# A change to a kernel

A Trainium2 kernel in raw Bass. Each change is traced through the code before it is run; then its result is given, and at the end why.

## The inputs

From the reference program:

~~~python
D_MODEL = 1024
BATCH = 1
SEQ = 256
DEPTH = 2
HEAD_DIM = 64
MOBA_HEADS = D_MODEL // (2 * HEAD_DIM)
MOBA_BLOCK = 256
MOBA_TOPK = 3
NSA_HEADS = D_MODEL // (2 * HEAD_DIM)
NSA_KV_GROUPS = 2
NSA_HEADS_PER_GROUP = NSA_HEADS // NSA_KV_GROUPS
NSA_CMP_BLOCK = 32
NSA_CMP_STRIDE = 16
NSA_CMP_HIDDEN = 256
NSA_SLC_BLOCK = 64
NSA_TOPN = 16
NSA_WINDOW = 512
NSA_FORCE_SCORE = 1e6
FOX_HEADS = D_MODEL // HEAD_DIM
D_FF = 4 * D_MODEL
REL_BUCKETS = 32
REL_MAX_DISTANCE = 1024
QUERY_BLOCK = 128
SEQ_ALIGN = MOBA_BLOCK
RMS_EPS = 1e-5
NEG_INF = -1e30
MOBA_W = MOBA_HEADS * HEAD_DIM
NSA_W = NSA_HEADS * HEAD_DIM
NSA_KV_W = NSA_KV_GROUPS * HEAD_DIM
EVEN_SPLITS = (MOBA_W, MOBA_W, MOBA_W, NSA_W) + (NSA_KV_W,) * 6 + (3 * NSA_HEADS,)
EVEN_IN = sum(EVEN_SPLITS)
FOX_W = FOX_HEADS * HEAD_DIM
ODD_SPLITS = (FOX_W, FOX_W, FOX_W, FOX_HEADS)
ODD_IN = sum(ODD_SPLITS)
N_BIAS_HEADS = MOBA_HEADS + NSA_HEADS
DEPTH_2 = 1
ATTN_HEADS = 8
ATTN_QK_DIM = 32
Q_BLOCK = 128
def setup_inputs(seed=0):
    out = dict(first_inputs(seed))
    for name, value in second_inputs(seed + 1).items():
        if name != "x":
            out[name + "_2"] = value
    return out
def setup_inputs(seed=0):
    import zlib
    import numpy as np
    out = dict(_drawn_inputs(seed))
    spreads = {}
    factors = {'mix_norm': 3.726,
     'cmp_pos_k': 7.781,
     'lambda_q1_2': 8.0,
     'lambda_k1_2': 8.0,
     'lambda_q2_2': 3.782,
     'lambda_k2_2': 34.928,
     'attn_subln_g_2': 2.985,
     'conv_b_2': 3.722,
     'ffn2_post_g_2': 3.587}
    for name, (base, spread) in spreads.items():
        noise = np.random.default_rng([zlib.crc32(name.encode()), seed]).standard_normal(out[name].shape)
        drawn = base * np.exp(spread * noise) if base else spread * noise
        out[name] = __import__('jax').numpy.asarray(drawn.astype(out[name].dtype))
    for name, factor in factors.items():
        out[name] = (out[name] * factor).astype(out[name].dtype)
    return out
~~~

## The kernel

This version passes the check below. Parts that the changes do not touch are left out, as marked.

~~~python
from contextlib import ExitStack
import numpy as np
import concourse.bass as bass
from concourse import mybir
F32 = mybir.dt.float32
F32R = mybir.dt.float32r
BF16 = mybir.dt.bfloat16
ALU = mybir.AluOpType
ACT = mybir.ActivationFunctionType
AX = mybir.AxisListType.X
NEG = -1e30
D = 1024
KT = 8
# ... lines 14 to 25 left out
        for runs in ntiles:
# ... lines 27 to 167 left out
    def wait_ge(self, sem, value):
        if self.met.get(sem.name, 0) < value:
            self.met[sem.name] = value
            self.g.wait_ge(sem, value)
    def wait(self, token):
        if token:
            self.wait_ge(*token)
    def link(self, ins):
        ins.then_inc(self.step, 1)
        self.n += 1
    def settle(self):
        if self.n:
            self.wait_ge(self.step, self.n)
class Gemm:
    def __init__(self, name, kind, nt, nk, per, drain, kmajor=0, after=2, fixed=(), wide=False):
        self.name, self.kind, self.nt, self.nk, self.per = name, kind, nt, nk, per
        self.drain, self.kmajor, self.after, self.fixed = drain, kmajor, after, fixed
        self.blocks, self.events = [], []
        self.bank, self.free, self.end, self.out, self.lows = {}, {}, {}, {}, {}
        self.lowered = name in ("up0", "up1", "gate1", "gate2")
        order = []
        if kind == "cols":
            n0 = 0
            if per == 2 * nk:
                n0 = kmajor or 2
                order += [(n, k, n // 2, 2 * k + n if name == "r" else n % 2 * nk + k) for k in range(nk) for n in range(n0)]
            elif kmajor:
                n0 = kmajor
                order += [(n, k, (k * n0 + n) // per, (k * n0 + n) % per) for k in range(nk) for n in range(n0)]
            elif per == nk:
                order += [(n, k, n, k) for n in range(2) for k in range(nk - 1)]
                order += [(n, nk - 1, n, nk - 1) for n in range(2)]
                n0 = 2
            for n in range(n0, nt):
                for k in range(nk):
                    at = n * nk + k
                    order.append((n, k, at // per, at % per))
            shared = kmajor if wide else 6 if drain == "pg" else nt
            self.tiles = [(n, n + 1) for n in range(0, shared, 2)] + [(n,) for n in range(shared, nt)]
        elif kind == "toks":
            order = [(0, k, k // per, k % per) for k in range(nk)]
            self.tiles = [(), ()]
        elif kind == "line":
            order = [(0, k, k // per, k % per) for k in range(nk)]
            self.tiles = [()]
        else:
            self.tiles = [()]
        self.order, self.wide = order, wide
        self.chunks = 1 + max((o[2] for o in order), default=-1)
    def unit(self, n):
        return next((u for u, tiles in enumerate(self.tiles) if n in tiles), 0)
    def split(self, n):
        return self.wide and len(self.tiles[self.unit(n)]) == 1
    def done(self, j):
        return self.out[self.unit(2 * j + 1)]
def gemms():
# ... lines 224 to 230 stand in the diff
        Gemm("kc", "small", 1, 0, 0, "ev_dve"), Gemm("vc", "small", 1, 0, 0, "ev_dve"),
        Gemm("ev0", "toks", 512, 8, 4, "ev_act"),
        Gemm("cs0", "small", 1, 0, 0, "ev_dve"), Gemm("cs1", "small", 1, 0, 0, "ev_dve"),
        Gemm("ev1", "toks", 280, 8, 4, "ev_act"),
        Gemm("even", "attention", 0, 0, 0, ""),
        Gemm("eo", "cols", 8, 8, 16, "h_eo", fixed=(3, 4), wide=True),
        Gemm("up0", "cols", FF, 8, 16, "ev_dve", wide=True),
        Gemm("down0", "cols", 8, FF, 16, "ev_dve", wide=True),
        Gemm("on", "line", 16, 8, 8, "ev_dve"),
        Gemm("oq", "cols", 8, 8, 16, "ev_dve", wide=True), Gemm("turn1", "small", 1, 0, 0, "ev_dve"),
        Gemm("ok", "cols", 8, 8, 16, "ev_dve", wide=True),
        Gemm("ov0", "toks", 512, 8, 4, "ev_act"), Gemm("ov1", "toks", 512, 8, 4, "ev_act"),
        Gemm("odd", "attention", 0, 0, 0, ""),
        Gemm("oo", "cols", 8, 8, 16, "h_oo", fixed=(3, 4), wide=True),
        Gemm("up1", "cols", FF, 8, 16, "ev_dve", wide=True),
        Gemm("down1", "cols", 8, FF, 16, "ev_dve", wide=True),
        Gemm("gate1", "cols", 2 * F2, 8, 16, "ev_dve", wide=True), Gemm("ffn1", "cols", 8, F2, 11, "pg"),
        Gemm("mu", "cols", 12, 8, 16, "ev_dve", kmajor=4, after=6, fixed=(3, 4)), Gemm("mz", "cols", 8, 8, 16, "ev_dve"),
        Gemm("mn", "line", 16, 8, 8, "ev_dve"),
        Gemm("mq", "cols", 4, 8, 16, "ev_dve"), Gemm("turn2", "small", 1, 0, 0, "ev_dve"),
        Gemm("mk", "cols", 4, 8, 16, "ev_dve"),
        Gemm("xt0", "small", 1, 0, 0, "ev_dve"), Gemm("xt1", "small", 1, 0, 0, "ev_dve"),
        Gemm("xt2", "small", 1, 0, 0, "ev_dve"), Gemm("xt3", "small", 1, 0, 0, "ev_dve"),
        Gemm("cb0", "small", 1, 0, 0, "ev_act"), Gemm("cb1", "small", 1, 0, 0, "ev_act"),
        Gemm("mv", "toks", 512, 8, 4, "ev_act"),
        Gemm("mixer", "attention", 0, 0, 0, ""),
        Gemm("mo", "cols", 8, 12, 16, "pg", kmajor=4, fixed=(3, 4, 0, 1, 2)),
        Gemm("gate2", "cols", 2 * F2, 8, 16, "ev_dve", kmajor=4, after=6, fixed=(5, 6, 0, 1, 2, 3, 4), wide=True),
        Gemm("ffn2", "cols", 8, F2, 11, "pg"),
# ... lines 260 to 266 stand in the diff
            G.free = dict(last)
            last.update(after[G.name])
            continue
        for p in range(len(G.tiles)):
            b = G.fixed[p] if p < len(G.fixed) else RING[ring % len(RING)]
            ring += p >= len(G.fixed)
            G.bank[p], G.free[p] = b, last.get(b)
            drained[G.drain] += len(G.tiles[p]) if G.drain == "pg" else 1
            G.out[p] = (S[G.drain], drained[G.drain])
# ... lines 276 to 284 left out
        for i, (n, k, c, at) in enumerate(G.order):
            left_chunk[c], left_pair[pair(n)] = i, i
        seen = set()
        G.first = chunk
        for i, (n, k, c, at) in enumerate(G.order):
# ... lines 290 to 301 left out
                    G.events.append(("pair", p))
        early = [("pair", p) for p, tiles in enumerate(G.tiles) if tiles[0] < G.after] if G.kind == "cols" else [("pair", 0)]
        at = G.events.index(early[-1])
        late = G.events[at + 1:]
        G.events = [x for x in G.events[:at] if x not in early]
        G.events += [("after", max(i for kind, i in G.events if kind == "chunk"))] + early + late
        chunk += G.chunks
    ends.sort()
# ... lines 310 to 316 stand in the diff
        "table tp v0 v1 w0 w1 w2 wt x0 x1 x2 x3 xh xl y1 yd yn zero zs").split()
def build(nc, wstream, cdram, vdram, xdram, scratch, out):
    chunks = plan()
    widths = [sum(p[4] for p in c) for c in chunks]
    starts = np.concatenate([[0], np.cumsum([128 * w for w in widths])]).tolist()
    ctx = ExitStack()
    with ctx:
        S = {n: ctx.enter_context(nc.semaphore("s_" + n)) for n in SEMS}
        products = gemms()
        G = {p.name: p for p in products}
        end_of = count(products, S, {
            "even": {3: (S["mx"], 22), 4: (S["mx"], 22), 0: (S["ol"], 7), 1: (S["ol"], 8), 2: (S["mx"], 24), 5: (S["pt"], 12), 6: (S["ptd"], 12)},
            "odd": {3: (S["mx"], 38), 4: (S["mx"], 38), 0: (S["ol"], 8 + 7), 1: (S["ol"], 8 + 8), 2: (S["mx"], 40), 5: (S["pt"], 20), 6: (S["ptd"], 20)},
# ... lines 330 to 334 left out
        def place(name, n, dt=F32, at=None):
            size = n * (2 if dt == BF16 else 4)
            if at is None:
                o = top[0]
                top[0] += (size + 31) // 32 * 32
                assert top[0] <= nc.sbuf_usable_end, (name, top[0])
            else:
                o = at[0]
                at[0] += (size + 31) // 32 * 32
                assert at[0] <= at[1], (name, at)
            return nc.alloc_sbuf_tensor_at(name, [128, n], dt, offset=o)
# ... lines 346 to 366 left out
        ACC = place("acc", T)
# ... lines 368 to 374 left out
        EPS = place("eps", 2)
        CQ = place("cq", 144)
# ... lines 377 to 384 left out
        TF = [place(f"tf{i}", 512, at=f_at) for i in range(4)]
        SG = [place(f"sg{i}", T, at=f_at) for i in range(2)]
        TMP = [place(f"tmp{i}", 512) for i in range(2)]
        def mid():
            return [top[0], nc.sbuf_usable_end]
        def over(hi):
            return [ah_at + 1024 * hi, ah_at + 1024 * FF], [al_at + 1024 * hi, al_at + 1024 * FF]
        ra, rl, m = *over(KT), mid()
        e_qm, e_km, e_qn = (place(n, 4 * T, at=ra) for n in ("e_qm", "e_km", "e_qn"))
        e_ks = place("e_ks", 2 * T, at=ra)
        late = [ra[0], ra[0] + 16 * T]
        e_r = place("e_r", 4 * T, at=ra)
        e_bt = place("e_bt", 16 * 256, at=rl)
        e_v = [place(f"e_v{i}", 792, at=m) for i in range(2)]
        e_blkh = place("e_blkh", 2 * 480, F32R, at=rl)
        e_blkl = place("e_blkl", 2 * 480, F32R, at=rl)
        e_hz = place("e_hz", 256, at=late)
        e_hs = [place("e_hs", 256, at=late), SMALL[:, 256:512]]
        e_ht = place("e_ht", 2 * 30, at=ra)
        e_hr = place("e_hr", 2 * 256, at=ra)
        e_kc = place("e_kc", 32, at=ra)
        e_vc = place("e_vc", 128, at=ra)
        e_pc = place("e_pc", 512, at=late)
        e_ptc = [place(f"e_ptc{i}", 256, at=ra) for i in range(2)]
        ra, rl, m = *over(KT + 4), mid()
        o_q = place("o_q", 8 * T, at=ra)
        o_k = place("o_k", 8 * T, at=rl)
        o_v = [place("o_v0", D, at=ra), place("o_v1", D, at=rl)]
        o_bt = [place("o_bt0", 8 * T, at=ra), place("o_bt1", 8 * T, at=rl)]
        o_lf = place("o_lf", 32, at=m)
        o_ln = place("o_ln", 32, at=m)
        (ra, rl), m = over(12), mid()
        ra = [ra[0], ah_at + 1024 * (F2 + 2)]
        U = place("m_u", 12 * 259, at=rl)
        m_k = place("m_k", 4 * T, at=rl)
        m_cbt = place("m_cbt", 2 * 384, at=rl)
# ... lines 421 to 432 left out
        Y = nc.alloc_sbuf_tensor_at("y", [128, KT * T], F32, offset=ah_at + 1024 * (F2 + 2))
        PS = [ctx.enter_context(nc.psum_tensor(f"ps{i}", [128, 512], F32)) for i in range(8)]
# ... lines 435 to 472 left out
        def hi_to(e, c):
            while e.split < min(c + 1, len(chunks)):
# ... lines 475 to 480 left out
                e.g.activation(WH[i % HLN][:, 0:w], RAW[i % RAWN][:, 0:w], ACT.Copy).then_inc(S["hi"], 1)
        def hi_part(e, c, x):
# ... lines 483 to 487 left out
            ins = e.g.activation(WH[c % HLN][:, s], RAW[c % RAWN][:, s], ACT.Copy)
# ... lines 489 to 511 left out
        def act_gemm(e, p, after=None, drain=None, ahead=2, first=None):
# ... lines 513 to 522 left out
        def dve_gemm(e, p, behind, after=None, drain=None, ahead=2, first=None, between=None, tight=0):
# ... lines 524 to 536 left out
        def pe_chunk(e, c, at=0):
            e.wait_ge(S["lo"], stream_no(c, at))
            return WH[c % HLN], WL[c % HLN]
        def pe_cols(e, p, ks, xb, ready, after=None, part=slice(None)):
# ... lines 541 to 544 left out
            for n, k, c, at, fresh, signals in p.blocks[part]:
                b = p.bank[p.unit(n)]
# ... lines 547 to 567 left out
        def pe_toks(e, p, ready):
            w = p.nt
            for _, k, c, at, fresh, signals in p.blocks:
                wh, wl = pe_chunk(e, c, at)
                ready(e, k)
                rh, rl = wh[:, at * w:at * w + w], wl[:, at * w:at * w + w]
                for tb in range(2):
                    if k == 0:
                        e.wait(p.free[tb])
                    o = PS[p.bank[tb]][:, 0:w]
# ... lines 578 to 580 left out
                    ins = e.g.matmul(o, XH[:, s], rl, start=False, stop=k == KT - 1)
                    if signals and tb == 1:
                        ins.then_inc(S["gemm"], 1)
        def pe_narrow(e, p, ready, after=None):
# ... lines 585 to 602 left out
        def act_split(e, n, k):
            e.wait_ge(S["d_v"], 16)
            if n == 4:
                e.wait_ge(S["const"], 2)
            e.g.activation(XH[:, tile(k)], H[:, tile(k)], ACT.Copy, scale=gain(n, k)).then_inc(S["xh"], 1)
        def act_square(e, n, k):
            for i in range(sums_of(n)):
                mth = (k + i) % 2
                q = SQ[:, mth * T:mth * T + T] if k else (ACC, ACC2)[i][:, :]
                if sums_of(n) == 2 and k >= 2:
                    e.wait_ge(S["acc"], acc_no(n, k - 1, 1 - i))
                elif k >= 3:
                    e.wait_ge(S["acc"], acc_no(n, k - 2))
# ... lines 616 to 620 left out
        def dve_split(e, n, k):
            e.wait_ge(S["d_v"], 16)
# ... lines 623 to 625 left out
        def pool_sum(e, n, k):
            for i in range(sums_of(n)):
                mth = (k + i) % 2
                e.wait_ge(S["sq"], sq_no(n, k, i))
                if k > 1:
                    e.wait_ge(S["acc"], acc_no(n, k - 1, i))
                acc = (ACC, ACC2)[i][:, :]
                e.g.tensor_tensor(acc, acc, SQ[:, mth * T:mth * T + T], ALU.add).then_inc(S["acc"], 1)
# ... lines 634 to 636 left out
        def pe_finish(n, free, toks=True):
            def f(e):
                for t in free:
                    e.wait(t)
                e.wait_ge(S["d_c"], 16)
                if n > 4:
                    e.wait_ge(S["ysum"], n - 4)
                else:
                    e.wait_ge(S["acc"], acc_no(n, KT - 1, sums_of(n) - 1))
# ... lines 646 to 659 left out
        def rsqrt_sums(e, w, eps, no):
            e.wait_ge(S["eps"], 1)
            e.g.activation(RB[:, 0:w], PS[MISC][:, 0:w], ACT.Ln,
                           bias=EPS[:, 0:1] if eps == 1e-5 else EPS[:, 1:2]).then_inc(S["rl"], 1)
            e.wait_ge(S["rl"], no)
# ... lines 665 to 675 left out
        def dve_finish(n, eps, toks=True, then=None):
            def f(e):
                w = norm_width(n, toks)
                a, b = RT[:, 0:w], RT[:, T + 2:T + 2 + w]
                e.wait_ge(S["rl"], ln_no(n))
# ... lines 681 to 687 left out
        def act_finish(n, eps, toks=True):
            def f(e):
                w = norm_width(n, toks)
                e.wait_ge(S["nrm"], n + 1)
                rsqrt_sums(e, w, eps, ln_no(n)).then_inc(S["ry"], 1)
# ... lines 693 to 699 left out
        def dve_to(p, dst, n, by=None):
            def drain(e, u):
# ... lines 702 to 708 left out
                if p.split(tiles[0]):
# ... lines 710 to 712 left out
                    e.g.tensor_tensor(dst[:, s], tf[:, 0:T], tf[:, T:2 * T], ALU.add).then_inc(S["ev_dve"], 1)
                else:
                    e.g.tensor_tensor(two(dst[:, s]), src, r, ALU.mult).then_inc(S["ev_dve"], 1)
            return drain
        def act_low(e, p, u, o):
            e.wait_ge(*p.end[u])
            e.g.activation(o, PS[p.bank[u]][:, T:2 * T], ACT.Copy).then_inc(S["low"], 1)
        def dve_high(e, p, u, o):
            e.wait_ge(S["low"], p.lows[u])
            return e.g.tensor_tensor(o, PS[p.bank[u]][:, 0:T], o, ALU.add)
        def act_toks(p, dst, lo, n):
            def drain(e, tb):
                e.wait_ge(*p.end[tb])
                e.wait_ge(S["r"], n + 1)
                e.g.activation(dst[tb][:, lo:lo + p.nt], PS[p.bank[tb]][:, 0:p.nt], ACT.Copy,
                               scale=rt(tb)).then_inc(S["ev_act"], 1)
            return drain
        class Attention:
# ... lines 731 to 733 left out
            def bank(self, i):
# ... lines 735 to 745 left out
        def turned(j):
            return (S["ptd" if j % 2 else "pt"], j // 2 + 1) if j < 40 else (S["pt"], j - 20 + 1)
# ... lines 748 to 755 left out
        def act_exp_biased(e, A, i):
            p = PB[i % 4]
            e.wait_ge(S["mx"], A.base + i + 1)
            e.g.activation(p[:, 0:128], p[:, 0:128], ACT.Exp, scale=-1.0, bias=nm(i)[:, 0:1], accum_out=sm(i)[:, 0:1])
            e.g.activation(p[:, 128:384], p[:, 128:384], ACT.Exp, scale=-1.0, bias=nm(i)[:, 1:2],
                           accum_out=sm(i)[:, 1:2]).then_inc(S["ex"], 1)
        def dve_max_biased(e, A, i, first, second):
            b, p = A.bank(i), PB[i % 4]
# ... lines 764 to 769 left out
        def act_turned(e, A, q):
# ... lines 771 to 774 left out
            e.g.activation(PT[j % 3][:, :], PS[A.turn_bank(q)][:, 0:384], ACT.Copy).then_inc(S["pt"], 1)
        def dve_max(e, A, i, last=True):
            b = A.bank(i)
# ... lines 778 to 786 left out
        def dve_turned(e, A, q):
# ... lines 788 to 791 left out
            e.g.tensor_copy(PT[j % 3][:, :], PS[A.turn_bank(q)][:, 0:384]).then_inc(S["ptd"], 1)
        def dve_reciprocal(e, A, q):
            e.wait_ge(S["ex"], A.base + q + 1)
            e.g.reciprocal(rs(q), sm(q)).then_inc(S["iv"], 1)
        def pool_weigh(e, A, q, no, gate=None):
            p, r = PB[q % 4], rs(q)
            e.wait_ge(S["iv"], no + 1)
# ... lines 799 to 801 left out
        def act_out(e, dst, src, pv, base):
            e.wait_ge(S["pv"], pv)
            e.g.activation(AH[:, tile(dst)], src, ACT.Copy).then_inc(S["oh"], 1)
# ... lines 805 to 811 left out
        def sp_begin(e):
# ... lines 813 to 818 left out
            e.g.dma_start(C[:, :], cdram).then_inc(S["d_c"], 16)
        def act_begin(e):
            e.g.dma_start(V[:, :], vdram).then_inc(S["d_v"], 16)
            for i, s in enumerate(quarters):
                e.g.dma_start(H[:, s], xdram[:, s]).then_inc(S[f"x{i}"], 16)
            e.g.preload_act_table_set("natural_log_exp_and_others")
            e.split = 2
            for k in range(KT):
                if k % 2 == 0:
                    s = quarters[k // 2]
                    e.wait_ge(S[f"q{k // 2}"], 16)
                    e.g.activation(WH[0][:, s], RAW[0][:, s], ACT.Copy).then_inc(S["hi"], 1)
# ... lines 831 to 835 left out
            for i, s in enumerate(halves):
                e.wait_ge(S[f"v{i}"], 16)
                e.g.activation(WH[1][:, s], RAW[1][:, s], ACT.Copy).then_inc(S["hi"], 1)
# ... lines 839 to 851 left out
        def pool_begin(e):
            e.g.memset(EPS[:, 0:1], 1e-5)
            e.g.memset(EPS[:, 1:2], 1e-6).then_inc(S["eps"], 1)
            pool_norm(e, 0)
            e.wait_ge(S["d_c"], 16)
# ... lines 857 to 865 left out
            ins.then_inc(S["const"], 1)
            e.wait_ge(S["d_v"], 16)
            e.g.tensor_tensor(g12[:, :], v_("final"), v_("f1pre"), ALU.mult).then_inc(S["const"], 1)
        EVEN = Attention(0, 24, (3, 4, MISC, 2), (5, 6), 0)
        def spread_bias(e, half):
            e.wait_ge(S["d_scr"], 16)
# ... lines 872 to 875 left out
        def sp_even(e):
# ... lines 877 to 879 left out
            for name in ("cmpk", "cmpv", "qn", "ks", "ev0"):
# ... lines 881 to 886 left out
        blk = [TMP[0], TF[3]]
        btv = e_bt[:, :].rearrange("p (h s) -> p h s", h=16)
        def pool_even(e):
            e.wait_ge(S["er"], 1)
            for i in range(2):
                pos = v_("posk" if i == 0 else "posv")
                for g in range(2):
                    bv = blk[i][:, 0:480].rearrange("p (m n) -> p m n", m=16)[:, :, g * 15:g * 15 + 15]
                    s = 2 * i + g
                    win = e_r[:, s * T:s * T + T]
                    wap = bass.AP(win.tensor, win.offset, [list(win.ap[0]), [2, 16], [16, 15]])
                    ins = e.g.tensor_tensor(bv, wap, pos.unsqueeze(2).broadcast_to([128, 16, 15]), ALU.add)
                ins.then_inc(S["blk"], 1)
            e.g.memset(e_hr[:, :], 0.0).then_inc(S["zero"], 1)
            e.wait_ge(S["blkl"], 2)
# ... lines 902 to 907 stand in the diff
                pool_weigh(e, EVEN, i, i, even_gate(i))
            pool_norm(e, 1)
        def act_even(e):
            def behind_norm(e):
                act_finish(0, 1e-5)(e)
                hi_to(e, G["qm"].first + 3)
                e.wait(G["r"].out[0])
                src = two(TF[2][:, :])
                for g in range(2):
                    ps = slice(64 * g, 64 * g + 64)
                    e.g.activation(erv[0:64, :, g, :], src[ps, :, :], ACT.Copy)
                    ins = e.g.activation(erv[64:128, :, g, 0:T - 1], src[ps, :, 1:T], ACT.Copy)
                ins.then_inc(S["er"], 1)
            act_gemm(e, G["r"])
            act_gemm(e, G["qm"], after=behind_norm)
            for i in range(2):
                sl = slice(i * 480, i * 480 + 480)
                e.wait_ge(S["blk"], i + 1)
                e.g.activation(e_blkh[:, sl], blk[i][:, 0:480], ACT.Copy).then_inc(S["blkh"], 1)
            e.wait_ge(S["row"], 1)
            row = TMP[1][0:16, 0:384]
            e.g.dma_start(bass.AP(scratch.tensor, 0, [[16 * 385, 16], [385, 16], [1, 384]]),
                          bass.AP(row.tensor, row.offset, [list(row.ap[0]), [0, 16], [1, 384]])).then_inc(S["d_scr"], 16)
            act_gemm(e, G["km"])
            for i, name in enumerate(("cmpk", "cmpv")):
                p = G[name]
                act_gemm(e, p)
# ... lines 935 to 941 stand in the diff
            spread_bias(e, 0)
            act_gemm(e, G["ev0"], drain=act_toks(G["ev0"], e_v, 0, 0))
            for tb in range(2):
                e.wait_ge(S["pcx"], tb + 1)
                e.g.activation(pcv[:, tb, :, 0:15], pcv[:, tb, :, 0:15], ACT.Exp).then_inc(S["pce"], 1)
            A = EVEN
            for i in range(A.n + 4):
                if i == 2:
# ... lines 950 to 952 left out
                    for tb in range(2):
                        gz = e_v[tb][:, 768:792]
                        e.wait_ge(*G["ev1"].out[tb])
                        e.g.activation(gz, gz, ACT.Exp, scale=-1.0).then_inc(S["gz"], 1)
# ... lines 957 to 965 left out
            act_gemm(e, G["eo"], drain=act_residual(S["h_eo"], 1))
# ... lines 967 to 977 left out
        def dve_residual(p, ready, n):
            def drain(e, k):
                h, ps = H[:, tile(k)], PS[p.bank[k]]
# ... lines 981 to 992 left out
        def dve_even(e):
            def first_norm(e):
# ... lines 995 to 997 left out
                e.g.tensor_tensor(two(TF[2][:, :]), two(PS[p.bank[0]][:, :]), rbx(2), ALU.mult).then_inc(S["ev_dve"], 1)
# ... lines 999 to 1004 left out
            dve_gemm(e, G["qm"], 1, first=first_norm, drain=dve_to(G["qm"], e_qm, 0, by=1),
                     between=table_row)
            for i in range(2):
                sl = slice(i * 480, i * 480 + 480)
                e.wait_ge(S["blkh"], i + 1)
                e.g.tensor_tensor(e_blkl[:, sl], blk[i][:, 0:480], f32(e_blkh[:, sl]), ALU.subtract).then_inc(S["blkl"], 1)
            lo_to(e, G["cmpk"].first + 1)
            dve_gemm(e, G["km"], 1, drain=dve_to(G["km"], e_km, 0), between=lambda e, c: lo_to(e, G["cmpv"].first))
# ... lines 1013 to 1025 stand in the diff
            e.wait_ge(*p.end[0])
            e.g.tensor_copy(e_ht[:, :], o[:, 0:60])
            e.wait_ge(S["zero"], 1)
            for jb in range(2):
                for g in range(2):
                    srcv = o[:, 64 + jb * 30 + g * 15:64 + jb * 30 + g * 15 + 15]
                    ins = e.g.tensor_copy(hrv[:, jb, g, :, 0:15], srcv.unsqueeze(1).broadcast_to([128, 4, 15]))
            ins.then_inc(S["ev_dve"], 1)
            dve_gemm(e, G["ks"], 0, drain=dve_to(G["ks"], e_ks, 0))
            for name, dst, n in (("kc", e_kc, 15), ("vc", e_vc, 128)):
                p = G[name]
                e.wait_ge(*p.end[0])
                e.g.tensor_copy(dst[:, 0:n], PS[p.bank[0]][:, 0:n]).then_inc(S["ev_dve"], 1)
# ... lines 1039 to 1041 left out
            e.wait_ge(S["bt1"], 128)
            for tb in range(2):
                n = 7 if tb == 0 else 15
                for g in range(2):
                    p = G[f"cs{g}"]
                    e.wait_ge(*p.end[0])
                    ov = PS[p.bank[0]][:, tb * 60:tb * 60 + 60].rearrange("p (h n) -> p h n", h=4)
# ... lines 1049 to 1051 left out
                    if tb:
                        ins.then_inc(S["ev_dve"], 1)
# ... lines 1054 to 1065 left out
            for i in range(A.n + 5):
# ... lines 1067 to 1072 left out
                if i == 12:
                    e.wait_ge(S["pcm"], 1)
                    e.g.tensor_copy(e_ptc[0][:, :], PS[0][:, 0:256])
                    e.g.tensor_copy(e_ptc[1][:, :], PS[0][:, 256:512]).then_inc(S["ptc"], 1)
# ... lines 1077 to 1087 left out
            dve_gemm(e, G["eo"], 1, drain=dve_residual(G["eo"], S["h_eo"], 1), between=behind_chunk(1))
        def dve_even_gates(e, tb):
# ... lines 1090 to 1093 left out
            e.g.reciprocal(gz, gz).then_inc(S["gated"], 1)
# ... lines 1095 to 1097 left out
            e.link(e.g.reciprocal(ss, ss))
            e.settle()
            e.wait_ge(S["gated"], tb + 1)
# ... lines 1101 to 1113 left out
        def pe_even(e):
# ... lines 1115 to 1121 left out
            for i, name in enumerate(("cmpk", "cmpv")):
                p = G[name]
                o = PS[p.bank[0]][0:30, 0:256]
                e.wait(p.free[0])
                e.wait_ge(S["blkl"], i + 1)
# ... lines 1127 to 1137 left out
            o = PS[p.bank[0]]
            e.wait(p.free[0])
            e.wait(G["cmpv"].out[0])
            for i in range(2):
                for jb in range(2):
                    c = 64 * i + 30 * jb
                    ins = e.g.transpose(o[:, c:c + 30], e_hs[i][0:30, jb * 128:jb * 128 + 128], c_("ident")[0:30, 0:30])
# ... lines 1145 to 1149 left out
            for g in range(2):
                for jb in range(2):
                    ins = e.g.matmul(PS[p.bank[0]][64 * g:64 * g + 64, 0:15], v_("w2k", 64 * jb, 64),
# ... lines 1153 to 1156 left out
            for g in range(2):
                for jb in range(2):
                    ins = e.g.matmul(PS[p.bank[0]][:, g * 64:g * 64 + 64],
# ... lines 1160 to 1164 left out
            for g in range(2):
                p = G[f"cs{g}"]
                o = PS[p.bank[0]]
# ... lines 1168 to 1260 left out
        def act_mlp(e, l):
            p, n = G[f"up{l}"], 1 + 2 * l
            def turn(pair):
                e.wait_ge(S["sqr"], a_no(l, pair))
                e.g.activation(AH[:, pair * 512:pair * 512 + 512], TF[pair % 4][:, :], ACT.Copy).then_inc(S["ah"], 1)
# ... lines 1266 to 1269 left out
            def drain(e, u):
                pair = u // 2
                if pair >= 4:
                    e.wait_ge(S["al"], a_no(l, pair - 4))
# ... lines 1274 to 1286 left out
        def dve_mlp(e, l):
            p, d, n = G[f"up{l}"], G[f"down{l}"], 1 + 2 * l
            def turn(pair):
                s = slice(pair * 512, pair * 512 + 512)
                e.wait_ge(S["ah"], a_no(l, pair))
                e.g.tensor_tensor(AL[:, s], TF[pair % 4][:, :], f32(AH[:, s]), ALU.subtract).then_inc(S["al"], 1)
            def drain(e, u):
                pair = u // 2
                dve_high(e, p, u, TF[pair % 4][:, u % 2 * T:u % 2 * T + T]).then_inc(S["ev_dve"], 1)
# ... lines 1296 to 1302 left out
            def drain_down(e, k):
# ... lines 1304 to 1306 left out
                e.g.tensor_tensor(two(tmp[:, :]), two(PS[d.bank[k]][:, :]), rbx(2, RQ), ALU.mult).then_inc(S["ev_dve"], 1)
# ... lines 1308 to 1314 left out
        def pe_mlp(e, l):
            free = [(S["ex"], 24 if l == 0 else 39)]
            def ready(e, k):
                e.wait_ge(S["al"], a_no(l, k // 2))
# ... lines 1319 to 1321 left out
        def sp_odd(e):
            for name in ("on", "oq", "ok"):
                sp_gemm(e, G[name])
            e.wait_ge(S["bt0"], 128)
            e.wait_ge(S["bt1"], 128)
            e.wait_ge(S["cq"], 1)
            e.g.dma_start(bass.AP(scratch.tensor, 0, [[T, 16], [1, T]]), TMP[1][0:16, 0:T]).then_inc(S["d_scr"], 16)
            sp_gemm(e, G["ov0"])
            e.wait_ge(S["d_scr"], 32)
# ... lines 1331 to 1355 left out
        def softplus_act(e, o, n, at):
            a, u = SMALL[:, 256:256 + n], SMALL[:, 320:320 + n]
            e.wait_ge(S["sp_a"], at)
            e.g.activation(a, a, ACT.Exp).then_inc(S["sp_e"], 1)
# ... lines 1360 to 1368 left out
        def dve_turn_narrow(e, p, dst, bias):
            e.wait_ge(*p.end[0])
            e.g.tensor_tensor(dst.rearrange("p (b h) -> p b h", b=2),
                              PS[p.bank[0]][:, 0:32].rearrange("p (b h) -> p b h", b=2),
                              bias.unsqueeze(1).broadcast_to([128, 2, 16]), ALU.add).then_inc(S["ev_dve"], 1)
        def dve_narrow(p, n):
            def drain(e, _):
                e.wait_ge(*p.end[0])
                e.wait_ge(S["r"], n + 1)
                e.g.tensor_tensor(TMP[0][0:16, 0:T], PS[p.bank[0]][0:16, 0:T], RB[0:16, 0:T],
                                  ALU.mult).then_inc(S["ev_dve"], 1)
            return drain
        def act_odd(e):
# ... lines 1382 to 1398 left out
            act_gemm(e, G["oo"], drain=act_residual(S["h_oo"], 3))
        def dve_odd(e):
# ... lines 1401 to 1410 left out
            e.wait_ge(S["cum"], 1)
            e.g.tensor_scalar(TMP[1][0:16, 0:T], PS[MISC][0:16, 0:T], -1.0, None, ALU.mult).then_inc(S["cq"], 1)
# ... lines 1413 to 1429 left out
            dve_gemm(e, G["oo"], 1, drain=dve_residual(G["oo"], S["h_oo"], 3), between=behind_chunk(3))
        def pe_odd(e):
# ... lines 1432 to 1440 left out
            e.g.matmul(o[0:16, 128:256], o_lf[:, 16:32], c_("tri"), start=False, stop=True).then_inc(S["cum"], 1)
# ... lines 1442 to 1472 left out
        def pe_odd_scores(e, h):
            A = ODD
            if h == 0:
                e.wait_ge(S["ex"], 24)
                e.wait_ge(S["cq"], 1)
                e.wait_ge(S["const"], 1)
# ... lines 1479 to 1501 left out
        def act_ffn(e, f):
            p, n = G[f"gate{f}"], 4 if f == 1 else 6
            def turn(j):
                e.wait_ge(S["gp"], f_no(f, j))
                e.g.activation(AH[:, tile(j)], TF[j % 4][:, 0:T], ACT.Copy).then_inc(S["fah"], 1)
            def silu(j):
# ... lines 1508 to 1510 left out
                e.g.activation(SG[j % 2][:, :], TF[j % 4][:, 0:T], ACT.Silu).then_inc(S["gs"], 1)
# ... lines 1512 to 1542 left out
        def dve_ffn(e, f):
# ... lines 1544 to 1547 left out
            def drain(e, u):
                i = p.tiles[u][-1]
                j, tf = i // 2, TF[i // 2 % 4][:, :]
                if p.split(i):
                    src = tf
                    ins = dve_high(e, p, u, tf[:, i % 2 * T:i % 2 * T + T])
                    if i % 2 == 0:
                        ins.then_inc(S["ev_dve"], 1)
# ... lines 1556 to 1563 left out
                e.g.tensor_tensor(two(tf), two(src), rbx(2), ALU.mult).then_inc(S["ev_dve"], 1)
# ... lines 1565 to 1607 left out
        def pool_post(e, p, at):
            for pair in range(3):
                q = TMP[pair % 2]
                e.wait_ge(S["psa"], 3 * at + pair + 1)
                if pair:
# ... lines 1613 to 1615 left out
                    e.g.tensor_tensor(ACC[:, :], ACC[:, :], q[:, T:2 * T], ALU.add).then_inc(S["psb"], 1)
                    e.wait_ge(S["psb"], 3 * at + pair + 1)
                else:
                    e.g.tensor_tensor(ACC[:, :], q[:, 0:T], q[:, T:2 * T], ALU.add).then_inc(S["psb"], 1)
                    e.wait_ge(S["psb"], 3 * at + pair + 1)
            e.wait_ge(S["pss"], 2 * at + 1)
            e.g.tensor_tensor(ACC[:, :], ACC[:, :], SQ[:, 0:T], ALU.add).then_inc(S["psq"], 1)
            if at == 2:
                for k in range(1, KT, 2):
                    e.wait_ge(S["pg"], KT * at + k + 1)
# ... lines 1626 to 1630 left out
        def act_post(e, p, at, first=None):
            def squares(e, pair):
                e.wait_ge(*p.end[pair])
                ps = PS[p.bank[pair]]
                if pair < 3:
                    if pair == 2:
                        e.wait_ge(S["psb"], 3 * at + 1)
                    e.g.activation(TMP[pair % 2][:, :], ps[:, :], ACT.Square).then_inc(S["psa"], 1)
                else:
                    x = slice(0, T) if pair == 3 else slice(T, 2 * T)
                    e.g.activation(SQ[:, x], ps[:, x], ACT.Square).then_inc(S["pss"], 1)
# ... lines 1642 to 1644 left out
        def act_new_tiles(e, at, n):
# ... lines 1646 to 1648 left out
            for pair in range(4):
                s = slice(pair * 512, pair * 512 + 512)
                e.g.activation(Y[:, s], H[:, s], ACT.Square).then_inc(S["ysq"], 1)
        def dve_post(e, p, at, factor):
            a, b = RT[:, 0:T], RT[:, T + 2:2 * T + 2]
            gname = ("f1post", "mixpost", "f2post")[at]
            def scale(k):
                e.g.scalar_tensor_tensor(out=Y[:, tile(k)], in0=PS[p.bank[p.unit(k)]][:, T * (k % 2):T * (k % 2) + T],
                                         scalar=v_(gname, k, 1), in1=RB[:, 0:T], op0=ALU.mult,
                                         op1=ALU.mult).then_inc(S["pg"], 1)
            def add(k):
                e.wait_ge(S["pg"], KT * at + k + 1)
                e.g.tensor_tensor(H[:, tile(k)], H[:, tile(k)], Y[:, tile(k)], ALU.add).then_inc(S["pn_v"], 1)
            e.wait_ge(S["rl"], ln_no(at=at))
            e.link(e.g.tensor_scalar(a, PS[MISC][:, 0:T], 1e-6, None, ALU.add))
            e.wait_ge(S["py"], at + 1)
            rsqrt_dve(e, a, b, RB[:, 0:T], factor).then_inc(S["pr"], 1)
            e.wait_ge(S["pr"], at + 1)
# ... lines 1667 to 1681 left out
            e.wait_ge(S["ysq"], 4 * at + 4)
# ... lines 1683 to 1686 left out
            e.g.tensor_tensor(ACC[:, :], Y[:, 0:256], Y[:, 256:512], ALU.add).then_inc(S["ysum"], 1)
        def pe_post(e, p, at, free):
# ... lines 1689 to 1693 left out
            e.wait_ge(S["pss"], 2 * at + 2)
# ... lines 1695 to 1704 left out
        def sp_end(e):
            for k in range(1, KT, 2):
# ... lines 1707 to 1709 left out
                e.g.dma_start(out[:, s], H[:, s]).then_inc(S["d_out"], 16)
            e.wait_ge(S["d_out"], 64)
# ... lines 1712 to 1732 left out
        def act_mixer(e):
            def silu_u(pair):
                for f in (2 * pair, 2 * pair + 1):
                    e.wait_ge(S["cvd"], f + 1)
                    e.g.activation(uv[:, f, 3:259], TF[f % 4][:, 0:T], ACT.Silu).then_inc(S["cts"], 1)
            def drain_u(e, slot):
# ... lines 1739 to 1741 left out
                if 0 <= pair < 6:
                    e.wait(G["mu"].out[pair])
                    e.wait_ge(S["zero"], 3)
                    for f in (2 * pair, 2 * pair + 1):
                        if f >= 4:
                            e.wait_ge(S["cts"], f - 4 + 1)
                        e.g.activation(TF[f % 4][:, 0:T], uv[:, f, 0:T], ACT.Identity, scale=v_("convw", 4 * f, 1),
                                       bias=v_("convb", f, 1)).then_inc(S["cva"], 1)
# ... lines 1750 to 1752 left out
            def drain_z(e, pair):
# ... lines 1754 to 1757 left out
                e.g.activation(zs, zs, ACT.Silu).then_inc(S["zs"], 1)
# ... lines 1759 to 1770 left out
            def mixed_high(e, t, src):
                if t in (1, 2, 3, 8, 9, 10, 11):
                    e.wait_ge(S["sy"], 8)
                e.g.activation(AH[:, tile(t)], src, ACT.Copy).then_inc(S["mh"], 1)
            def first_factor(e, no, a, o):
                e.wait_ge(S["nb_m"], no)
                e.wait_ge(S["eps"], 1)
# ... lines 1778 to 1780 left out
                e.g.activation(o, o, ACT.Exp, scale=-0.5).then_inc(S["nb_y"], 1)
# ... lines 1782 to 1786 left out
            e.g.activation(SMALL[:, 160:176], v_("alog"), ACT.Exp).then_inc(S["ea"], 1)
            act_gemm(e, G["mk"])
            act_decay(e, 0)
            for g in range(2):
                p = G[f"cb{g}"]
                e.wait_ge(*p.end[0])
                e.g.activation(m_cbt[:, g * 384:g * 384 + 384], PS[p.bank[0]][:, 0:384], ACT.Copy).then_inc(S["ev_act"], 1)
            act_decay(e, 1)
            e.wait_ge(S["lam_d"], 1)
            e.g.activation(LAM[:, 0:2], LAM[:, 0:2], ACT.Exp).then_inc(S["lam_a"], 1)
            act_gemm(e, G["mv"], drain=act_toks(G["mv"], m_v, 0, 5))
            A = MIX
            for i in range(ROUNDS):
# ... lines 1800 to 1810 left out
                if i < 8:
                    e.wait_ge(S["iw"], i + 1)
# ... lines 1813 to 1816 left out
                    ins.then_inc(S["dga"], 1)
# ... lines 1818 to 1827 left out
                if i % 2 and 0 <= s < 4:
                    e.wait_ge(S["pv"], A.pv_base + 2 * s + 2)
                    e.g.activation(m_oa[:, tile(s)], PS[OB][:, 0:256], ACT.Copy).then_inc(S["oa"], 1)
# ... lines 1831 to 1846 left out
        def pool_mixer(e):
# ... lines 1848 to 1854 left out
            def gated(k):
                acc, y = (ACC, ACC2)[k // 4][:, :], Y[:, tile(k)]
# ... lines 1857 to 1860 left out
                if k % 4 == 0:
                    e.g.tensor_tensor(acc, y, y, ALU.mult).then_inc(S["gq"], 1)
                else:
# ... lines 1864 to 1867 left out
                    e.g.tensor_tensor(acc, acc, sq, ALU.add).then_inc(S["gq"], 1)
# ... lines 1869 to 1872 left out
            for i in range(ROUNDS):
                if i < 8:
                    e.wait_ge(S["iv"], A.base + i + 1)
# ... lines 1876 to 1879 left out
                    ins.then_inc(S["dgp"], 1)
# ... lines 1881 to 1891 left out
        def dve_mixer(e):
            def taps_u(pair):
                for f in (2 * pair, 2 * pair + 1):
                    c = TF[f % 4][:, 0:T]
                    e.wait_ge(S["cva"], f + 1)
# ... lines 1897 to 1902 left out
                    ins.then_inc(S["cvd"], 1)
            def drain_u(e, pair):
# ... lines 1905 to 1907 left out
                e.g.tensor_tensor(uv[:, f0:f0 + 2, 3:259], two(PS[p.bank[pair]][:, :]), rbx(2),
                                  ALU.mult).then_inc(S["ev_dve"], 1)
# ... lines 1910 to 1929 left out
            e.wait_ge(S["ea"], 1)
# ... lines 1931 to 1933 left out
            ins.then_inc(S["adt"], 1)
            dve_gemm(e, G["mk"], 0, drain=dve_to(G["mk"], m_k, 5))
            e.wait_ge(S["adt"], 1)
# ... lines 1937 to 1939 left out
            e.wait_ge(S["cum"], 2)
            e.g.tensor_scalar(NA, PS[MISC][:, 0:32], -1.0, None, ALU.mult).then_inc(S["na"], 1)
            for x in range(4):
                tb, half, p = x // 2, x % 2, G[f"xt{x}"]
                e.wait_ge(*p.end[0])
                e.g.tensor_tensor(m_xdt[tb][:, half * 512:half * 512 + 512].rearrange("p (h d) -> p h d", d=64),
                                  PS[p.bank[0]][:, :].rearrange("p (h d) -> p h d", d=64),
                                  DT[:, tb * 16 + half * 8:tb * 16 + half * 8 + 8].unsqueeze(2).broadcast_to([128, 8, 64]),
                                  ALU.mult).then_inc(S["ev_dve"], 1)
# ... lines 1949 to 1962 left out
            def weighted(p):
# ... lines 1964 to 1966 left out
                e.g.tensor_tensor(m[:, :], m[:, :], cbt(2 * p + 1), ALU.mult).then_inc(S["smv"], 1)
# ... lines 1968 to 1975 left out
            for i in range(ROUNDS):
# ... lines 1977 to 1981 left out
                if i < 8:
                    j = 2 * i
                    e.wait_ge(S["ex"], A.base + j + 1)
                    e.g.reciprocal(rs(j), sm(j)).then_inc(S["iv"], 1)
# ... lines 1986 to 1988 left out
                    e.g.tensor_scalar(rs(j + 1), rs(j + 1), LAM[:, 2:3], None, ALU.mult).then_inc(S["iw"], 1)
# ... lines 1990 to 2024 left out
        def pe_mixer(e):
# ... lines 2026 to 2032 left out
            e.wait_ge(S["adt"], 1)
            e.wait_ge(S["r"], 6)
            e.g.matmul(o[:, 0:16], c_("tri"), ADT[:, 0:16], start=True, stop=True)
            e.g.matmul(o[:, 16:32], c_("tri"), ADT[:, 16:32], start=True, stop=True).then_inc(S["cum"], 1)
            pe_decay(e, 0)
            e.wait_ge(S["cts"], 12)
# ... lines 2039 to 2110 left out
        def pe_states(e, p):
# ... lines 2112 to 2117 left out
            e.wait_ge(S["smv"], p + 1)
# ... lines 2119 to 2144 left out
        def pe_mixer_turn(e, h):
# ... lines 2146 to 2148 left out
            e.wait_ge(S["dgp"], h + 1)
            e.wait_ge(S["dga"], h + 1)
# ... lines 2151 to 2248 left out
~~~

## The check

Each version is built for the chip and then run in the instruction-level simulator with its race detector on. The run must end, and the outputs must be finite and agree with the reference within bounds. A version can fail by a data race, a semaphore race, a deadlock, NaN or inf, wrong values, a read of memory that it has not written, or a refusal by the build. The simulator fills memory that was never written with NaN and refuses most reads of bytes that still belong to an earlier tile.

## Change 1, to the kernel above

~~~diff
--- before.py
+++ after.py
@@ -224,7 +224,7 @@
     return [
         Gemm("r", "cols", 2, 8, 16, "ev_dve", kmajor=2),
         Gemm("qm", "cols", 4, 8, 16, "ev_dve", wide=True), Gemm("km", "cols", 4, 8, 16, "ev_dve", fixed=(4,), wide=True),
-        Gemm("cmpk", "line", 1, 16, 8, "ev_dve"), Gemm("cmpv", "line", 1, 16, 8, "ev_dve"),
+        Gemm("cmpk", "line", 1, 16, 8, "ev_pool"), Gemm("cmpv", "line", 1, 16, 8, "ev_pool"),
         Gemm("qn", "cols", 4, 8, 16, "ev_dve", wide=True),
         Gemm("hs", "small", 1, 0, 0, "ev_dve"),
         Gemm("ks", "cols", 2, 8, 16, "ev_dve", wide=True),
@@ -260,7 +260,7 @@
     ]
 def count(products, S, after):
     ends, chunk, done, ring, lows = [], 0, 0, 0, 0
-    drained = {"ev_dve": 0, "ev_act": 0, "h_eo": 0, "h_oo": 0, "pg": 0}
+    drained = {"ev_dve": 0, "ev_act": 0, "ev_pool": 0, "h_eo": 0, "h_oo": 0, "pg": 0}
     last = {}
     for G in products:
         if G.kind == "attention":
@@ -310,7 +310,7 @@
     return [e for _, e in ends]
 def stream_no(c, at=0):
     return 1 + at // 4 if c == 0 else 5 + at // 8 if c == 1 else 5 + c
-SEMS = ("dga dgp iw smv er ct0 ct1 gated iv ptd rl eps psa psb pss pr ysq ysum acc adt ah al blk blkh blkl bt0 bt1 const cq cts cum cva cvd cz d_c d_out d_scr d_v ea "
+SEMS = ("ev_pool dga dgp iw smv er ct0 ct1 gated iv ptd rl eps psa psb pss pr ysq ysum acc adt ah al blk blkh blkl bt0 bt1 const cq cts cum cva cvd cz d_c d_out d_scr d_v ea "
         "ev_act ev_dve rel low ex fah fal gemm gp gq gs gz h_down0 h_down1 h_eo h_oo hi lam_a lam_d lf lo mh ml mx na "
         "nb_a nb_m nb_y nrm oa oh ol om pa pce pcm pct pcx pg pmm pn_p pn_v psq pt ptc pv py q0 q1 q2 q3 r ra "
         "ra2 row rq ry ry2 sbq sc sd smu sp_a sp_e sp_l sp_u spl sq sqr step_act step_dve step_pool sx sy "
@@ -902,6 +902,12 @@
             e.link(e.g.memset(e_pc[:, :], 0.0))
             e.settle()
             e.g.memset(pcv[:, 0, :, 7:15], NEG).then_inc(S["zero"], 1)
+            for i in range(2):
+                hz = e_hz[0:30, :]
+                e.wait_ge(S["cz"], i + 1)
+                e.link(e.g.tensor_scalar(hz, hz, 1.0, None, ALU.add))
+                e.settle()
+                e.g.tensor_tensor(e_hs[i][0:30, :], e_ptc[0][0:30, :], hz, ALU.divide).then_inc(S["ev_pool"], 1)
             for i in range(EVEN.n):
                 if i == 8:
                     e.wait_ge(S["gated"], 2)
@@ -935,7 +941,8 @@
                 e.wait_ge(*p.end[0])
                 if i:
                     e.wait(G["cmpk"].out[0])
-                e.g.activation(e_hz[0:30, :], PS[p.bank[0]][0:30, 0:256], ACT.Exp, scale=-1.0).then_inc(S["cz"], 1)
+                e.g.activation(e_hz[0:30, :], PS[p.bank[0]][0:30, 0:256], ACT.Exp, scale=-1.0)
+                e.g.activation(e_ptc[0][0:30, :], PS[p.bank[0]][0:30, 0:256], ACT.Copy).then_inc(S["cz"], 1)
             act_gemm(e, G["qn"])
             spread_bias(e, 1)
             act_gemm(e, G["ks"])
@@ -1013,13 +1020,6 @@
             for i, name in enumerate(("cmpk", "cmpv")):
                 p = G[name]
                 dve_gemm(e, p, 0)
-                e.wait_ge(S["cz"], i + 1)
-                hz = e_hz[0:30, :]
-                e.link(e.g.tensor_scalar(hz, hz, 1.0, None, ALU.add))
-                e.settle()
-                e.link(e.g.reciprocal(hz, hz))
-                e.settle()
-                e.g.tensor_tensor(e_hs[i][0:30, :], PS[p.bank[0]][0:30, 0:256], hz, ALU.mult).then_inc(S["ev_dve"], 1)
             dve_gemm(e, G["qn"], 0, drain=dve_to(G["qn"], e_qn, 0, by=1))
             p = G["hs"]
             o = PS[p.bank[0]]
~~~

### Trace

1. Hunks in order.
- `gemms()`: cmpk and cmpv take drain "ev_pool".
- `count`: `drained` gains the key "ev_pool".
- `SEMS`: one new semaphore, ev_pool.
- `pool_even`: a two-trip loop over `e_hz`, `e_ptc[0]` and `e_hs[i]`. It waits cz, steps step_pool and increments ev_pool.
- `act_even`: Exp loses its increment. A Copy of the same PSUM block goes to `e_ptc[0][0:30, :]` and carries cz.
- `dve_even`: the add, reciprocal and multiply go, with their cz waits, settles and ev_dve increments.

2. Counts. Each of cmpk and cmpv is "line" with `self.tiles = [()]`, so one p. `drained[G.drain] += ... else 1` gives `cmpk.out[0]` = (ev_pool, 1) and `cmpv.out[0]` = (ev_pool, 2). The Pool loop increments once per trip, reaching 1 and 2. DVE drops exactly two ev_dve increments, and `count` drops two from ev_dve, so every later computed ev_dve target moves by the same two. `S[G.drain]` finds the name, since `SEMS` now holds it. Only Pool increments ev_pool, and the numbers agree.

3. Operands on Pool. The Trainium skill's PSUM page says GpSimd cannot touch PSUM. `tensor_scalar(hz, hz, 1.0, None, ALU.add)` uses SBUF only. `tensor_tensor(e_hs[i][0:30, :], e_ptc[0][0:30, :], hz, ALU.divide)` reads two SBUF tensors. `e_hs[1]` is `SMALL[:, 256:512]`, and the mixer also slices SMALL as an SBUF operand. Shapes are [30, 256] on all three, starting at partition 0. The Trainium skill does not say which ALU operations GpSimd takes in tensor_tensor; divide stays a modest unknown, with no line showing a refusal.

4. Where do the bytes of `e_ptc[0]` lie? `ra` receives e_qm, e_km, e_qn (1024 floats each), e_ks 512 and e_r 1024. `late = [ra[0], ra[0] + 16 * T]` is 4096 bytes, exactly e_r. Next come e_ht 60 (padded to 64), e_hr 512, e_kc 32 and e_vc 128, then e_ptc. So e_ptc[0] is past e_r and shares nothing with the late tiles. Inside late: e_hz takes bytes 0-1023, e_hs[0] 1024-2047 and e_pc 2048-4095. From `over(KT)`, e_ptc[0] begins 8192 + 4*(4608+64+512+32+128) = 29568 bytes past ah_at. If F2 is about 22 this lies inside Y. The printed Y accesses are in post and mixer code, after even attention, so nothing printed uses Y at this time.

5. ACT, trip i=0. `e.wait_ge(*p.end[0])` covers the matmuls, then Exp writes e_hz and Copy writes e_ptc[0]. cz becomes 1 on Copy. Does this cover Exp? The skill's PSUM page calls ScalarE's queue strict FIFO and says engine-attached updates fire on completion; `act_exp_biased` likewise increments once for a pair of activations, both of whose results are consumed. Strict issue with later completion leaves a small question of principle, but the two instructions run on one engine, so Exp finishes first in an in-order pipeline. There is no dependence between the two outputs.

6. ACT overwriting e_hz, whose bytes are e_r's. Pool reads e_r for blk; ACT has waited `S["blk"], i + 1` for both i before km. That closes the write-after-read. ACT itself wrote e_r earlier, and Pool waited er before reading.

7. Pool, trip i=0. cz >= 1 is met, add in place, link, `settle` waits for the step count, then the divide reads the finished hz. The wait for a Pool-to-Pool dependency is present. The divide writes e_hs[0] over e_r columns 256-511, whose blk reads finished before blk reached 2. That chain runs blk, blkh, blkl, and Pool waited `S["blkl"], 2`. e_pc's memset is disjoint.

8. Trip i=1. ACT waits `G["cmpk"].out[0]` = ev_pool 1 before Exp overwrites hz and Copy overwrites e_ptc[0]; both were last read by the divide that increments ev_pool. This closes the reuse of the single staging tile. Pool then sees cz 2, which it could not meet early because only the second Copy brings it. It writes SMALL[256:512]. DVE work before blkl 2 is ordered ahead by Pool's wait.

9. Is there a cycle? Pool waits cz 1, which needs cmpk's matmuls, which need `S["blkl"], i + 1` and converted chunks. Pool has already released blk 1 and 2, zero 1 and zero 2. ACT waits ev_pool 1, which needs cz 1 and the `S["blkl"], 2` that Pool waits for ahead of its loop. PE's hs waits ev_pool 2. DVE's hs copy waits PE and zero 1, already given. The first `pool_weigh` needs iv from later attention, and none of the new waits depends on it. Every edge points backward in work.

10. Removed DVE waits, cz 1 and 2. DVE may now run ahead into qn's drain, which writes e_qn and perhaps TF. TF[3] is blk[1]: its ACT read is ordered by `S["blkh"], i + 1`. e_hz and e_hs are untouched by DVE now. For e_ht and hrv, `e.wait_ge(*p.end[0])` for hs follows PE's `e.wait(G["cmpv"].out[0])`, so the old order is regained there.

11. PSUM release. The banks of cmpk and cmpv are now read by ACT only. The lines recording `last` are left out; the printed `e.wait(p.free[0])` and `G.out` suggest the next owner waits ev_pool, and ev_pool follows cz, which follows both ACT reads. The handover holds through the chain.

12. Later reuse of e_ptc[0]: at i == 12 DVE writes it after `S["pcm"], 1`. DVE also passed hs.end, which lies behind PE's ev_pool 2, so both Pool reads are ordered first. PE reads both e_hs tiles only after ev_pool 2.

13. Values. x/(1+exp(-x)) replaces x times the reciprocal. With exp = inf both forms give 0 for finite x. Only rounding differs. Rows 30-127 of the staging tile stay unwritten and unread until DVE's write at i == 12, since every access before it is [0:30].

14. Weighing. No race, cycle or stale read follows from the printed lines. The riskiest new access is ACT's second Copy into e_ptc[0], closed by `e.wait(G["cmpk"].out[0])`, now counted on ev_pool. What remains is Pool divide's acceptance by the builder and the unseen lines. The forecast is a pass.

Verdict before the run: it passes the check (chance of passing: 82 in 100).

### Result

The version was refused by the build.

~~~text
AssertionError: tensor_tensor on nc.gpsimd: divide with in0 dt.float32, in1 dt.float32 and out dt.float32 has no Pool-engine datapath: with a floating-point out the Pool engine runs only pow, or add, subtract and mult on floating-point inputs (neuron-cc: NCC_IBIR766 "the Pool engine only supports pow/add/subtract/mult for float TensorTensor", or NCC_IXCG966 / NCC_IXCG083 when in0 is a 32- or 64-bit integer); use nc.vector.tensor_tensor
  line 2245, in kernel: build(nc, aps["wstream"], aps["consts"], aps["vecs"], aps["xt"], scratch, out)
  line 2190, in build: @block.gpsimd
  line 2194, in _: pool_even(e)
  line 910, in pool_even: e.g.tensor_tensor(e_hs[i][0:30, :], e_ptc[0][0:30, :], hz, ALU.divide).then_inc(S["ev_pool"], 1)
~~~

## Trying a fix

The build refuses line 910 in `pool_even`: with float32 in0, in1 and out, `tensor_tensor` on the Pool engine runs only pow, add, subtract and mult. The change moved the sigmoid's tail from DVE, where it was a reciprocal and a multiply, to Pool and folded both into `ALU.divide`. Steps 3 and 14 of the trace left that operation as an unknown. A repair has to form x/(1+exp(-x)) on Pool from the allowed operations: raise the sum to the power -1, then multiply by the staged x. The exponents can stand in `e_ptc[1]`, whose printed DVE write comes only at i == 12. Keeping the work on Pool preserves the change; moving the divide to `nc.vector` would undo its aim. No other printed Pool instruction uses divide.

~~~diff
--- before.py
+++ after.py
@@ -903,4 +903,5 @@
             e.settle()
             e.g.memset(pcv[:, 0, :, 7:15], NEG).then_inc(S["zero"], 1)
+            e.link(e.g.memset(e_ptc[1][0:30, :], -1.0))
             for i in range(2):
                 hz = e_hz[0:30, :]
@@ -908,5 +909,7 @@
                 e.link(e.g.tensor_scalar(hz, hz, 1.0, None, ALU.add))
                 e.settle()
-                e.g.tensor_tensor(e_hs[i][0:30, :], e_ptc[0][0:30, :], hz, ALU.divide).then_inc(S["ev_pool"], 1)
+                e.link(e.g.tensor_tensor(hz, hz, e_ptc[1][0:30, :], ALU.pow))
+                e.settle()
+                e.g.tensor_tensor(e_hs[i][0:30, :], e_ptc[0][0:30, :], hz, ALU.mult).then_inc(S["ev_pool"], 1)
             for i in range(EVEN.n):
                 if i == 8:
~~~

Pow and mult are both on the message's list. The linked memset and add are settled before pow, and pow before mult, so Pool reads finished bytes. An infinite sum gives 0, as the reciprocal did. DVE's later write of `e_ptc[1]` lies behind ev_pool 2. The ev_pool count is unchanged and no space is added. The risks are left-out aliases of `e_ptc[1]` and a second fault that the refusal hid; a pass is likely. Chance of passing: 80 in 100.

The patched version passed the check.

The run confirms that the build takes pow and mult on Pool and that the outputs agree with the reference; the patched version was not run on a chip. It cures the fault for the check, keeping the sigmoid's tail on Pool. It gives up the single divide for two operations with a `settle` between them, and it borrows `e_ptc[1]` for the exponents. No run tested that memset's ordering alone.

## Why change 1 failed

The build's message is the source of the rule: a Pool `tensor_tensor` with a floating-point output is limited to a short list of operations, and divide is not on it. Before the change the block ran on DVE as `e.g.reciprocal(hz, hz)` and an `ALU.mult`, so Pool was given no quotient to form.

On a chip. The build refuses this version, so no program exists and nothing reaches a chip.

The trace in hindsight. Step 3 went wrong. It wrote that "divide stays a modest unknown, with no line showing a refusal", so it named the doubt but weighed it lightly because no printed line refused it. Step 14 carried the same doubt into a forecast of a pass.

The printed code offered a warning but not the rule. The printed Pool `tensor_tensor` calls in the kernel before the change use only `ALU.add` and `ALU.mult`, and the removed DVE block formed the quotient by `reciprocal` and `ALU.mult`. The divide was the first of its kind among the printed Pool calls and deserved the largest share of the risk. The checks of memory space and operand shape in step 3 did not bear on it.

The byte sum in step 4 (29568) and the counts in step 2 recount correctly. Step 5 inferred from a FIFO queue that Exp finishes before Copy. The patched version keeps that pair with its single increment of cz, and the check raised no race on it; that says nothing of a chip.

To carry over. When arithmetic moves from DVE to the Pool engine, check each ALU operation together with its dtypes against what Pool runs: for a `tensor_tensor` on float inputs and output the message allows pow, add, subtract and mult, not divide. An operation that no other printed Pool call uses is a reason to check that list, not a sign of refusal by itself: no printed Pool call used pow before the patch, and the build took it.
